# A change to a kernel

A Trainium2 kernel in Tile. Each change is traced through the code before it is run; then its result is given, and at the end why.

## The inputs

From the reference program:

~~~python
D_MODEL = 2048
BATCH = 1
SEQ = 1024
DEPTH = 1
N_MIXERS = 4
MIX_WIDTH = D_MODEL
RMS_EPS = 1e-6
NEG_INF = -1e30
S5_GROUP = 16
S5_GROUPS = MIX_WIDTH // S5_GROUP
S5_STATE = 64
S5_DT_MIN = 1e-3
S5_DT_MAX = 1e-1
DIFF_HEADS = 16
DIFF_HEAD_DIM = MIX_WIDTH // (2 * DIFF_HEADS)
Q_BLOCK = 128
MOBA_HEADS = 16
MOBA_HEAD_DIM = MIX_WIDTH // MOBA_HEADS
MOBA_BLOCK = 256
MOBA_TOPK = 3
MOBA_Q_CHUNK = 16
SWA_Q_HEADS = 32
SWA_KV_HEADS = 4
SWA_HEAD_DIM = MIX_WIDTH // SWA_Q_HEADS
SWA_WINDOW = 128
kernel_name = 'hybrid_s5_diff_moba_swa_trunk'
_drawn_inputs = setup_inputs
def setup_inputs(seed: int = 0) -> dict:
    key = jax.random.key(seed)
    ks = jax.random.split(key, 32)
    f32 = jnp.float32
    d, e = D_MODEL, MIX_WIDTH
    n_a, n_b, n_c, n_d = (_n_layers_of(0), _n_layers_of(1), _n_layers_of(2), _n_layers_of(3))
    g, p, c = S5_GROUPS, S5_STATE, S5_GROUP
    def nrm(k, shape, scale):
        return jax.random.normal(k, shape, f32) * scale
    swa_cols = SWA_Q_HEADS * SWA_HEAD_DIM + 2 * SWA_KV_HEADS * SWA_HEAD_DIM + e
    n_idx = jnp.arange(p, dtype=f32)
    return {
        'x': nrm(ks[0], (BATCH, SEQ, d), 1.0),
        'pre_norm': 1.0 + nrm(ks[1], (DEPTH, d), 0.02),
        'post_norm': 1.0 + nrm(ks[2], (DEPTH, d), 0.02),
        's5_w_in': nrm(ks[3], (n_a, d, 2 * e), d ** -0.5),
        's5_a_re': -0.5 + nrm(ks[4], (n_a, g, p), 0.01),
        's5_a_im': math.pi * n_idx + nrm(ks[5], (n_a, g, p), 0.01),
        's5_log_dt': jax.random.uniform(ks[6], (n_a, g), f32, math.log(S5_DT_MIN), math.log(S5_DT_MAX)),
        's5_b_re': nrm(ks[7], (n_a, g, p, c), (2 * c) ** -0.5),
        's5_b_im': nrm(ks[8], (n_a, g, p, c), (2 * c) ** -0.5),
        's5_c_re': nrm(ks[9], (n_a, g, c, p), 0.5),
        's5_c_im': nrm(ks[10], (n_a, g, c, p), 0.5),
        's5_d': nrm(ks[11], (n_a, e), 1.0),
        's5_w_glu': nrm(ks[12], (n_a, e, e), e ** -0.5),
        's5_b_glu': nrm(ks[13], (n_a, e), 0.01),
        's5_w_out': nrm(ks[14], (n_a, e, d), e ** -0.5),
        'diff_w_in': nrm(ks[15], (n_b, d, 4 * e), d ** -0.5),
        'diff_lq1': nrm(ks[16], (n_b, DIFF_HEAD_DIM), 0.1),
        'diff_lk1': nrm(ks[17], (n_b, DIFF_HEAD_DIM), 0.1),
        'diff_lq2': nrm(ks[18], (n_b, DIFF_HEAD_DIM), 0.1),
        'diff_lk2': nrm(ks[19], (n_b, DIFF_HEAD_DIM), 0.1),
        'diff_subln': 1.0 + nrm(ks[20], (n_b, 2 * DIFF_HEAD_DIM), 0.02),
        'diff_w_out': nrm(ks[21], (n_b, e, d), e ** -0.5),
        'moba_w_in': nrm(ks[22], (n_c, d, 4 * e), d ** -0.5),
        'moba_w_out': nrm(ks[23], (n_c, e, d), e ** -0.5),
        'swa_w_in': nrm(ks[24], (n_d, d, swa_cols), d ** -0.5),
        'swa_sinks': nrm(ks[25], (n_d, SWA_Q_HEADS), 0.5),
        'swa_w_out': nrm(ks[26], (n_d, e, d), e ** -0.5),
    }
def setup_inputs(seed=0):
    import zlib
    import numpy as np
    out = dict(_drawn_inputs(seed))
    spreads = {}
    factors = {'post_norm': 3.904, 's5_a_re': 8.0, 's5_b_glu': 8.0}
    for name, (base, spread) in spreads.items():
        noise = np.random.default_rng([zlib.crc32(name.encode()), seed]).standard_normal(out[name].shape)
        drawn = base * np.exp(spread * noise) if base else spread * noise
        out[name] = jnp.asarray(drawn.astype(out[name].dtype))
    for name, factor in factors.items():
        out[name] = (out[name] * factor).astype(out[name].dtype)
    return out
~~~

## The kernel

This version passes the check below.

~~~python
import math
from collections import deque
from contextlib import ExitStack
import concourse.bass as bass
import concourse.tile as tile
from concourse import mybir
from concourse._compat import with_exitstack
F32 = mybir.dt.float32
F32R = mybir.dt.float32r
I32 = mybir.dt.int32
AF = mybir.ActivationFunctionType
OP = mybir.AluOpType
AX = mybir.AxisListType
EPS = 1e-6
NS = 8
NK = 128
GC = 16
NP = 64
MAGIC = 1.5 * 2.0 ** 23
def _poly(op, v, out, z, coefs):
    op(v.tensor_scalar, out, z, coefs[0], coefs[1], op0=OP.mult, op1=OP.add)
    for c in coefs[2:]:
        op(v.tensor_tensor, out, out, z, op=OP.mult)
        op(v.tensor_scalar, out, out, c, None, op0=OP.add)
def _exp(op, v, pool, out, x, shape):
    xc = pool.tile(shape, F32, name="ex_x")
    n = pool.tile(shape, F32, name="ex_n")
    r = pool.tile(shape, F32, name="ex_r")
    p = pool.tile(shape, F32, name="ex_p")
    e = pool.tile(shape, I32, name="ex_e")
    op(v.tensor_scalar, xc, x, -87.0, 88.0, op0=OP.max, op1=OP.min)
    op(v.tensor_scalar, n, xc, 1.44269504088896341, MAGIC, op0=OP.mult, op1=OP.add)
    op(v.tensor_scalar, n, n, -MAGIC, None, op0=OP.add)
    op(v.scalar_tensor_tensor, r, n, -0.693359375, xc, op0=OP.mult, op1=OP.add)
    op(v.scalar_tensor_tensor, r, n, 2.12194440e-4, r, op0=OP.mult, op1=OP.add)
    _poly(op, v, p, r, [1.9875691500e-4, 1.3981999507e-3, 8.3334519073e-3, 4.1665795894e-2,
                        1.6666665459e-1, 5.0000001201e-1])
    op(v.tensor_tensor, p, p, r, op=OP.mult)
    op(v.tensor_tensor, p, p, r, op=OP.mult)
    op(v.tensor_tensor, p, p, r, op=OP.add)
    op(v.tensor_scalar, p, p, 1.0, None, op0=OP.add)
    op(v.tensor_scalar, e, n, 127.0, 2.0 ** 23, op0=OP.add, op1=OP.mult)
    op(v.tensor_tensor, out, p, e.bitcast(F32), op=OP.mult)
def _rsqrt(nc, pool, dst, var, tag, n=1):
    v = nc.vector
    r = pool.tile([128, n], F32, name=tag + "_r")
    t = pool.tile([128, n], F32, name=tag + "_t")
    nc.scalar.activation(r, var, AF.Sqrt)
    v.reciprocal(r, r)
    v.tensor_tensor(t, r, r, op=OP.mult)
    v.tensor_tensor(t, t, var, op=OP.mult)
    v.tensor_scalar(t, t, -0.5, 1.5, op0=OP.mult, op1=OP.add)
    v.tensor_tensor(dst, r, t, op=OP.mult)
@with_exitstack
def s5_trunk_kernel(ctx: ExitStack, tc: tile.TileContext, x, pre_norm, post_norm, w_in, a_re, a_im,
                    log_dt, b_re, b_im, c_re, c_im, d_skip, w_glu, b_glu, w_out, out):
    nc = tc.nc
    v, act, pe = nc.vector, nc.scalar, nc.tensor
    D = x.shape[2]
    KT = D // 128
    G = D // GC
    HB = G // 4
    E2 = 2 * D
    x, out = x[0], out[0]
    w_in, w_glu, w_out = w_in[0], w_glu[0], w_out[0]
    consts = ctx.enter_context(tc.tile_pool(name="consts", bufs=1))
    actp = ctx.enter_context(tc.tile_pool(name="acts", bufs=4 * KT))
    wp = ctx.enter_context(tc.tile_pool(name="weights", bufs=3))
    ev = ctx.enter_context(tc.tile_pool(name="evac", bufs=3))
    ps = ctx.enter_context(tc.tile_pool(name="psum", bufs=4, space=bass.MemoryType.PSUM))
    dram = ctx.enter_context(tc.tile_pool(name="scratch", bufs=1, space=bass.MemoryType.DRAM))
    ctx.enter_context(tc.manual_schedule())
    def bank(tag):
        return ps.tile([128, 512], F32, tag=tag, name="ps_" + tag)
    pieces = []
    units = [(0, (0,)), (1, (0,)), (0, (1,)), (1, (1,))] + [(t, (0, 1)) for t in range(2, 2 * KT)]
    for t, _ in units:
        for k0 in range(0, KT, 4):
            pieces.append(("in", t, k0))
    for half in range(2):
        for n in range(D // 512):
            for kt in range(KT):
                pieces.append(("glu", n, kt))
        for n in range(D // 512):
            for kt in range(KT):
                pieces.append(("out", n, kt))
    last = len(pieces) - KT
    raw_t, hi_t, lo_t = {}, {}, {}
    def rows_cg(w, kt, c0):
        n = w.shape[1]
        return bass.AP(tensor=w.tensor, offset=w.offset + kt * 128 * n + c0,
                       ap=[[n, GC], [GC * n, 8], [1, 512]])
    def load_piece(i, ahead=False):
        if i >= len(pieces) or i >= last and not ahead:
            return
        kind, a, b = pieces[i]
        r = wp.tile([128, 512], F32, name="w_raw") if i < last else ev.tile([128, 512], F32, name="ev")
        raw_t[i] = r
        if kind == "in":
            src = w_in[b * 128:(b + 4) * 128, a * 128:(a + 1) * 128].rearrange("(k p) n -> p k n", p=128)
            nc.sync.dma_start(r.rearrange("p (k n) -> p k n", k=4), src)
        else:
            nc.sync.dma_start(r, rows_cg(w_glu if kind == "glu" else w_out, b, a * 512))
    def split_piece(i):
        if i >= len(pieces) or i not in raw_t:
            return
        r = raw_t.pop(i)
        if i >= last:
            h, l = actp.tile([128, 512], F32R, name="act"), actp.tile([128, 512], F32R, name="act")
        else:
            h, l = wp.tile([128, 512], F32R, name="w_hi"), wp.tile([128, 512], F32R, name="w_lo")
        if pieces[i][0] == "out":
            rv, hv, lv = r, h, l
        else:
            rv = r.rearrange("p (j g c) -> p j c g", j=4, c=GC)
            hv = h.rearrange("p (j c g) -> p j c g", j=4, c=GC)
            lv = l.rearrange("p (j c g) -> p j c g", j=4, c=GC)
        act.activation(hv, rv, AF.Copy)
        v.tensor_tensor(lv, rv, hv.bitcast(F32), op=OP.subtract)
        hi_t[i], lo_t[i] = h, l
    ident = consts.tile([128, 128], F32)
    kio = consts.tile([128, 128], F32)
    cmask = consts.tile([128, GC], F32)
    sgn = consts.tile([128, 1], F32)
    hpi = consts.tile([128, 1], F32)
    nc.gpsimd.iota(kio, pattern=[[1, 128]], base=0, channel_multiplier=-1,
                   allow_small_or_imprecise_dtypes=True)
    v.tensor_scalar(ident, kio, 0.0, None, op0=OP.is_equal)
    nc.gpsimd.iota(kio, pattern=[[1, 128]], base=0, channel_multiplier=0,
                   allow_small_or_imprecise_dtypes=True)
    v.tensor_tensor(cmask, ident[:, 0:16], ident[:, 32:48], op=OP.add)
    v.tensor_tensor(cmask, cmask, ident[:, 64:80], op=OP.add)
    v.tensor_tensor(cmask, cmask, ident[:, 96:112], op=OP.add)
    v.memset(sgn[0:64], 1.0)
    v.memset(sgn[64:128], -1.0)
    v.memset(hpi, math.pi / 2)
    gain = consts.tile([128, KT], F32)
    bhalf = consts.tile([128, KT], F32)
    dcol = consts.tile([128, HB], F32)
    tab2 = consts.tile([128, 3, G // 2], F32)
    tab_d = dram.tile([128, HB, 264], F32, name="tab_d")
    pw_d = dram.tile([8, G, 2, NP], F32, name="pw_d")
    bb_d = dram.tile([GC, G, 2, NP], F32, name="bb_d")
    u_d = [dram.tile([NS, GC, 8, NK], F32, name=f"u_d{t}") for t in range(KT)]
    g_d = [dram.tile([NS, GC, 8, NK], F32, name=f"g_d{t}") for t in range(KT)]
    z_d = [dram.tile([2, 128, 512], F32, name=f"z_d{t}") for t in range(KT)]
    NHP = 3
    hp_d = [dram.tile([128, 2, 128], F32, name=f"hp_d{i}") for i in range(NHP)]
    xk = x.rearrange("(k s) d -> s k d", s=NS)
    NQ = KT // 4
    p0 = ExitStack()
    keep = p0.enter_context(tc.tile_pool(name="keep", bufs=1))
    p0s = ExitStack()
    sm = p0s.enter_context(tc.tile_pool(name="small", bufs=1))
    ldt = sm.tile([G, 1], F32, name="ldt")
    lr = sm.tile([G, NP], F32, name="lr")
    li = sm.tile([G, NP], F32, name="li")
    gtmp = sm.tile([2 * KT, 128], F32, name="gtmp")
    dtmp = sm.tile([HB, 4, 32], F32, name="dtmp")
    rstd = sm.tile([128, NS], F32, name="rstd")
    var = sm.tile([128, NS], F32, name="var")
    ssq = sm.tile([128, NS, NQ], F32, name="ssq")
    act.activation(rstd[:, 0:1], hpi, AF.Sqrt)
    nc.gpsimd.dma_start(gtmp[:KT], pre_norm[0].rearrange("(k p) -> k p", p=128))
    nc.gpsimd.dma_start(gtmp[KT:], b_glu[0].rearrange("(k p) -> k p", p=128))
    v.memset(dtmp, 0.0)
    nc.gpsimd.dma_start(dtmp[:, :, :GC], d_skip[0].rearrange("(h j c) -> h j c", j=4, c=GC))
    hT = {}
    dg = {}
    xa = {}
    for s in range(4):
        for c in range(NQ):
            t = actp.tile([128, 512], F32, name="act")
            nc.sync.dma_start(t, xk[s][:, c * 512:(c + 1) * 512])
            xa[s, c] = t
    load_piece(0)
    for t, src in ((ldt, log_dt.rearrange("a g -> g a")), (lr, a_re[0]), (li, a_im[0])):
        nc.sync.dma_start(t, src)
    load_piece(1)
    load_piece(2)
    for half in range(2):
        for kt in range(KT):
            hT[kt, half] = (actp.tile([128, 512], F32R, name="act"), actp.tile([128, 512], F32R, name="act"))
    p0x = ExitStack()
    xp = p0x.enter_context(tc.tile_pool(name="xload", bufs=4))
    def load_x(s):
        t = xp.tile([128, D], F32, name="x_t")
        nc.sync.dma_start(t, xk[s])
        for c in range(NQ):
            xa[s, c] = t[:, c * 512:(c + 1) * 512]
    sqa = ev.tile([128, 512], F32, name="ev_t", bufs=2)
    sqv = ev.tile([128, 512], F32, name="ev")
    def sq_x(s, c):
        if c % 2 == 0:
            act.activation(sqa, xa[s, c], AF.Square, accum_out=ssq[:, s, c:c + 1])
        else:
            v.scalar_tensor_tensor(sqv, xa[s, c], 1.0, xa[s, c], op0=OP.mult, op1=OP.mult,
                                   accum_out=ssq[:, s, c:c + 1])
    def rstd_x(s0, n):
        c = slice(s0, s0 + n)
        v.tensor_reduce(var[:, c], ssq[:, c], axis=AX.X, op=OP.add)
        v.tensor_scalar(var[:, c], var[:, c], 1.0 / D, EPS, op0=OP.mult, op1=OP.add)
        _rsqrt(nc, sm, rstd[:, c], var[:, c], "xr%d" % n, n)
        for s in range(s0, s0 + n):
            dg[s] = xp.tile([128, 128], F32, name="dg%d" % (s % 4), bufs=1)
            v.tensor_scalar(dg[s], ident, rstd[:, s:s + 1], None, op0=OP.mult)
    def trans_x(half, kt, bk=None, js=(0, 1, 2, 3)):
        if kt >= KT:
            return
        pb = bank("s") if bk is None else bk
        c, o = divmod(kt * 128, 512)
        for j in js:
            pe.matmul(pb[:, j * 128:(j + 1) * 128], lhsT=xa[4 * half + j, c][:, o:o + 128], rhs=dg[4 * half + j],
                      start=True, stop=True)
        if js[-1] < 3:
            return pb
        h, l = hT[kt, half]
        act.activation(h, pb, AF.Copy, scale=gain[:, kt:kt + 1])
        v.scalar_tensor_tensor(l, pb, gain[:, kt:kt + 1], h.bitcast(F32), op0=OP.mult, op1=OP.subtract)
    ops = deque()
    def fill(n):
        for _ in range(n):
            if ops:
                ops.popleft()()
    def chain(lst):
        def op(f, *a, **k):
            lst.append(lambda: f(*a, **k))
        return op
    def small(name):
        return sm.tile([G, NP], F32, name=name)
    def merge(a, b):
        while a or b:
            for q in (a, b):
                if q:
                    ops.append(q.popleft())
    op = chain(ops)
    dt = sm.tile([G, 1], F32, name="dt")
    _exp(op, v, sm, dt, ldt, [G, 1])
    mag, th, lrdt = small("mag"), small("th"), small("lrdt")
    op(v.tensor_scalar, th, li, dt, None, op0=OP.mult)
    op(v.tensor_scalar, lrdt, lr, dt, None, op0=OP.mult)
    qa, qb = deque(), deque()
    _exp(chain(qa), v, sm, mag, lrdt, [G, NP])
    op = chain(qb)
    n_, r_, z_ = small("n_"), small("r_"), small("z_")
    op(v.tensor_scalar, n_, th, 2.0 / math.pi, MAGIC, op0=OP.mult, op1=OP.add)
    op(v.tensor_scalar, n_, n_, -MAGIC, None, op0=OP.add)
    op(v.scalar_tensor_tensor, r_, n_, -1.5703125, th, op0=OP.mult, op1=OP.add)
    op(v.scalar_tensor_tensor, r_, n_, -4.837512969970703125e-4, r_, op0=OP.mult, op1=OP.add)
    op(v.scalar_tensor_tensor, r_, n_, -7.54978995489188e-8, r_, op0=OP.mult, op1=OP.add)
    op(v.tensor_tensor, z_, r_, r_, op=OP.mult)
    sn, cs = small("sn"), keep.tile([G, NP], F32, name="cs")
    _poly(op, v, sn, z_, [-1.9515295891e-4, 8.3321608736e-3, -1.6666654611e-1])
    op(v.tensor_tensor, sn, sn, z_, op=OP.mult)
    op(v.tensor_tensor, sn, sn, r_, op=OP.mult)
    op(v.tensor_tensor, sn, sn, r_, op=OP.add)
    merge(qa, qb)
    op = chain(qa)
    _poly(op, v, cs, z_, [2.443315711809948e-5, -1.388731625493765e-3, 4.166664568298827e-2])
    op(v.tensor_tensor, cs, cs, z_, op=OP.mult)
    op(v.tensor_scalar, cs, cs, -0.5, None, op0=OP.add)
    op(v.tensor_tensor, cs, cs, z_, op=OP.mult)
    op(v.tensor_scalar, cs, cs, 1.0, None, op0=OP.add)
    op = chain(qb)
    m_, am, cq, sq_ = small("m_"), small("am"), small("cq"), keep.tile([G, NP], F32, name="sq_")
    op(v.tensor_scalar, m_, n_, 0.25, MAGIC, op0=OP.mult, op1=OP.add)
    op(v.tensor_scalar, m_, m_, -MAGIC, None, op0=OP.add)
    op(v.scalar_tensor_tensor, m_, m_, -4.0, n_, op0=OP.mult, op1=OP.add)
    op(v.tensor_scalar, am, m_, -1.0, None, op0=OP.mult)
    op(v.tensor_tensor, am, am, m_, op=OP.max)
    op(v.tensor_scalar, cq, am, -1.0, 1.0, op0=OP.mult, op1=OP.add)
    op(v.tensor_scalar, sq_, am, -1.0, 2.0, op0=OP.mult, op1=OP.add)
    op(v.tensor_tensor, sq_, sq_, m_, op=OP.mult)
    merge(qa, qb)
    pw = keep.tile([G, 9, 2, NP], F32, name="pw")
    pr, pi = pw[:, :, 0], pw[:, :, 1]
    ta = sm.tile([G, 4, NP], F32, name="ta")
    tb = sm.tile([G, 4, NP], F32, name="tb")
    ab_r, ab_i = pr[:, 1], pi[:, 1]
    op = chain(ops)
    op(v.tensor_tensor, ta[:, 0], cs, cq, op=OP.mult)
    op(v.tensor_tensor, tb[:, 0], sn, sq_, op=OP.mult)
    op(v.tensor_tensor, ta[:, 1], sn, cq, op=OP.mult)
    op(v.tensor_tensor, tb[:, 1], cs, sq_, op=OP.mult)
    op(v.tensor_tensor, ta[:, 0], ta[:, 0], tb[:, 0], op=OP.subtract)
    op(v.tensor_tensor, ta[:, 1], ta[:, 1], tb[:, 1], op=OP.add)
    op(v.tensor_tensor, ab_r, ta[:, 0], mag, op=OP.mult)
    op(v.tensor_tensor, ab_i, ta[:, 1], mag, op=OP.mult)
    op = chain(qa)
    den, fr, fi, am1, t3, t4 = z_, sq_, cs, cq, lrdt, th
    op(v.tensor_tensor, den, lr, lr, op=OP.mult)
    op(v.tensor_tensor, t4, li, li, op=OP.mult)
    op(v.tensor_scalar, am1, ab_r, -1.0, None, op0=OP.add)
    op(v.tensor_tensor, den, den, t4, op=OP.add)
    op(v.tensor_tensor, t3, am1, lr, op=OP.mult)
    op(v.tensor_tensor, t4, ab_i, li, op=OP.mult)
    op(v.reciprocal, den, den)
    op(v.tensor_tensor, t3, t3, t4, op=OP.add)
    op(v.tensor_tensor, t4, am1, li, op=OP.mult)
    op(v.tensor_tensor, fr, t3, den, op=OP.mult)
    op(v.tensor_tensor, t3, ab_i, lr, op=OP.mult)
    op(v.tensor_tensor, t3, t3, t4, op=OP.subtract)
    op(v.tensor_tensor, fi, t3, den, op=OP.mult)
    ch = keep.tile([G, 3, NP], F32, name="ch")
    tau = sn
    op(v.tensor_tensor, am, mag, mag, op=OP.mult)
    op(v.tensor_scalar, tau, r_, 4.0 / math.pi, None, op0=OP.mult)
    op(v.tensor_tensor, am, am, am, op=OP.mult)
    op(v.tensor_scalar, m_, tau, MAGIC, -MAGIC, op0=OP.add, op1=OP.add)
    op(v.tensor_tensor, ch[:, 0], am, am, op=OP.mult)
    op(v.tensor_tensor, tau, tau, m_, op=OP.subtract)
    op(v.tensor_scalar, ch[:, 1], tau, 96.0, -96.0, op0=OP.add, op1=OP.add)
    op(v.tensor_tensor, ch[:, 2], tau, ch[:, 1], op=OP.subtract)
    op = chain(qb)
    op(v.memset, pr[:, 0], 1.0)
    op(v.memset, pi[:, 0], 0.0)
    for lo_, n in ((1, 1), (2, 2), (4, 4)):
        sa = slice(1, 1 + n)
        so = slice(1 + lo_, 1 + lo_ + n)
        br = pr[:, lo_:lo_ + 1].to_broadcast([G, n, NP])
        bi = pi[:, lo_:lo_ + 1].to_broadcast([G, n, NP])
        op(v.tensor_tensor, ta[:, :n], pr[:, sa], br, op=OP.mult)
        op(v.tensor_tensor, tb[:, :n], pi[:, sa], bi, op=OP.mult)
        op(v.tensor_tensor, pr[:, so], ta[:, :n], tb[:, :n], op=OP.subtract)
        op(v.tensor_tensor, ta[:, :n], pr[:, sa], bi, op=OP.mult)
        op(v.tensor_tensor, tb[:, :n], pi[:, sa], br, op=OP.mult)
        op(v.tensor_tensor, pi[:, so], ta[:, :n], tb[:, :n], op=OP.add)
    merge(qb, qa)
    def vec_gain():
        pb = bank("s")
        pe.transpose(pb[:, :2 * KT], gtmp, ident[:2 * KT, :2 * KT])
        v.tensor_copy(gain, pb[:, :KT])
    def vec_rest():
        bperm = sm.tile([2 * KT, 128], F32, name="bperm")
        v.tensor_copy(bperm.rearrange("k (c g) -> k c g", c=GC), gtmp.rearrange("k (g c) -> k c g", c=GC))
        pb = bank("s")
        pe.transpose(pb[:, :2 * KT], bperm, ident[:2 * KT, :2 * KT])
        v.tensor_scalar(bhalf, pb[:, KT:2 * KT], 0.5, None, op0=OP.mult)
        pb = bank("s")
        pe.transpose(pb[:, :HB], dtmp.rearrange("h j c -> h (j c)"), ident[:HB, :HB])
        v.tensor_copy(dcol, pb[:, :HB])
    x_done = []
    def prep():
        while ops:
            fill(3)
            yield
        while not x_done:
            yield
        vec_rest()
        p0x.close()
        p0s.close()
        p1 = ExitStack()
        big = p1.enter_context(tc.tile_pool(name="prep", bufs=1))
        craw = big.tile([G, GC, 2, NP], F32, name="tabA")
        brw = big.tile([G, 2, NP, GC], F32, name="tabB")
        nc.gpsimd.dma_start(craw[:, :, 0], c_re[0])
        nc.gpsimd.dma_start(craw[:, :, 1], c_im[0])
        nc.gpsimd.dma_start(brw[:, 0], b_re[0])
        nc.gpsimd.dma_start(brw[:, 1], b_im[0])
        nc.gpsimd.dma_start(pw_d.rearrange("t g f p -> g t (f p)"), pw[:, :8].rearrange("g t f p -> g t (f p)"))
        yield
        pb = bank("s")
        for i in range(3):
            pe.transpose(pb[:NP, i * G:(i + 1) * G], ch[:, i], ident[:G, :G])
        pv = pb[:NP, :3 * G].rearrange("p (i q a) -> p i q a", i=3, a=2)
        v.tensor_copy(tab2[:NP], pv[:, :, :, 0])
        v.tensor_copy(tab2[NP:], pv[:, :, :, 1])
        yield
        pst = big.tile([128, HB, 2, 4, 9], F32, name="st3")
        for f, p in enumerate((pr, pi)):
            po = pst[:, :, f].rearrange("p h g t -> p t h g")
            for t0 in range(0, 9, 4):
                nt = min(4, 9 - t0)
                pb = bank("s")
                for j in range(nt):
                    pe.transpose(pb[:NP, j * G:(j + 1) * G], p[:, t0 + j], ident[:G, :G])
                pv = pb[:NP, :nt * G].rearrange("p (t h g) -> p t h g", t=nt, g=4)
                act.activation(po[:NP, t0:t0 + nt], pv, AF.Copy)
                v.tensor_copy(po[NP:, t0:t0 + nt], pv)
                yield
        nc.gpsimd.dma_start(tab_d[:, :, 192:264], pst.rearrange("p h f g t -> p h (f g t)"))
        def transposed(src, st, scale):
            o = st.rearrange("p h g c -> p c h g")
            for c0 in range(0, GC, 4):
                pb = bank("s")
                for j in range(4):
                    pe.transpose(pb[:, j * G:(j + 1) * G], src(c0 + j), ident[:G, :G])
                pv = pb[:, :4 * G].rearrange("p (c h g) -> p c h g", c=4, g=4)
                act.activation(o[:, c0:c0 + 4], pv, AF.Copy, scale=scale)
                yield pv, slice(c0, c0 + 4)
        st = big.tile([128, HB, 2, 4, GC], F32, name="st12")
        o2 = st[:, :, 1].rearrange("p h g c -> p c h g")
        for pv, c in transposed(lambda c: craw[:, c].rearrange("g a p -> g (a p)"), st[:, :, 0], sgn):
            v.tensor_scalar(o2[0:64, c], pv[64:128], -1.0, None, op0=OP.mult)
            v.tensor_scalar(o2[64:128, c], pv[0:64], -1.0, None, op0=OP.mult)
            yield
        nc.gpsimd.dma_start(tab_d[:, :, 0:128], st.rearrange("p h f g c -> p h (f g c)"))
        bb = big.tile([G, GC, 2, NP], F32, name="tabA")
        bsw = brw.rearrange("g a p c -> g a c p")
        frb = fr[:, None, :].to_broadcast([G, 8, NP])
        fib = fi[:, None, :].to_broadcast([G, 8, NP])
        for c0 in (0, 8):
            sl = slice(c0, c0 + 8)
            for o, a, b, op in ((0, 0, 1, OP.subtract), (1, 1, 0, OP.add)):
                t1 = ev.tile([128, 512], F32, name="ev_t", bufs=2).rearrange("g (c p) -> g c p", c=8)[:G]
                t2 = ev.tile([128, 512], F32, name="ev").rearrange("g (c p) -> g c p", c=8)[:G]
                v.tensor_tensor(t1, bsw[:, a, sl], frb, op=OP.mult)
                v.tensor_tensor(t2, bsw[:, b, sl], fib, op=OP.mult)
                yield
                v.tensor_tensor(bb[:, sl, o], t1, t2, op=op)
                yield
        nc.gpsimd.dma_start(bb_d.rearrange("c g f p -> g c (f p)"), bb.rearrange("g c a p -> g c (a p)"))
        st = big.tile([128, HB, 4, GC], F32, name="st3")
        yield
        yield
        for _ in transposed(lambda c: bb[:, c].rearrange("g a p -> g (a p)"), st, 1.0):
            yield
        nc.gpsimd.dma_start(tab_d[:, :, 128:192], st.rearrange("p h g c -> p h (g c)"))
        zpad = ev.tile([128, 128], F32, name="ev_t", bufs=2)
        v.memset(zpad, 0.0)
        for i in range(NHP):
            nc.gpsimd.dma_start(hp_d[i][:, 0], zpad)
        p1.close()
        p0.close()
        yield
    s5s = ExitStack()
    s5 = None
    S_b = []
    def s5_begin():
        nonlocal s5
        s5 = s5s.enter_context(tc.tile_pool(name="s5", bufs=1))
        t = s5.tile([128, 4, NK], F32, name="S")
        v.memset(t, 0.0)
        S_b.append(t)
    C0 = math.sqrt(2.0 / math.pi)
    rot = [128, 2, 2, NK]
    def s5_steps(h):
        st = {}
        blk, o = divmod(h, 2)
        def tab():
            st["t"] = s5.tile([128, 264], F32, name="tab", bufs=2)
            nc.sync.dma_start(st["t"], tab_d[:, h])
        def tab_in():
            n = G * 2 * NP
            st["P"] = s5.tile([128, 4, 2, NP], F32, name="pw")
            st["B"] = s5.tile([128, 4, 2, NP], F32, name="bb")
            a = pw_d[0, 4 * h]
            nc.sync.dma_start(st["P"].rearrange("p g f n -> p (g f n)"),
                              bass.AP(tensor=a.tensor, offset=a.offset, ap=[[n, 8], [0, GC], [1, 512]]))
            a = bb_d[0, 4 * h]
            nc.sync.dma_start(st["B"].rearrange("p g f n -> p (g f n)"),
                              bass.AP(tensor=a.tensor, offset=a.offset, ap=[[0, 8], [n, GC], [1, 512]]))
        def out_coef(part):
            t = st["t"]
            def cf(i):
                return t[:, 192 + 36 * i:228 + 36 * i].rearrange("p (g t) -> p g t", g=4)[:, :, :, None] \
                    .to_broadcast([128, 4, 9, GC])
            def fld(f):
                return t[:, 64 * f:64 * f + 64].rearrange("p (g c) -> p g c", g=4)[:, :, None, :] \
                    .to_broadcast([128, 4, 9, GC])
            if part == 0:
                st["Q"] = s5.tile([128, 4, 9, GC], F32, name="Q", bufs=2)
                v.tensor_tensor(st["Q"], cf(0), fld(0), op=OP.mult)
            elif part == 1:
                st["tmp"] = s5.tile([128, 4, 9, GC], F32, name="otmp")
                v.tensor_tensor(st["tmp"], cf(1), fld(1), op=OP.mult)
            else:
                v.tensor_tensor(st["Q"], st["Q"], st["tmp"], op=OP.add)
        def in_coef(part):
            P, B = st["P"], st["B"]
            shp = [128, 4, 2, NP]
            if part == 0:
                st["wa"] = s5.tile(shp, F32, name="rotcb")
                v.tensor_tensor(st["wa"], P[:, :, 0:1].to_broadcast(shp), B, op=OP.mult)
            elif part == 1:
                st["wb"] = s5.tile(shp, F32, name="rotsb")
                v.tensor_tensor(st["wb"], P[:, :, 1:2].to_broadcast(shp), B, op=OP.mult)
            else:
                W = st["W1"] = s5.tile([128, 4, 2, NP], F32, name="W1", bufs=2)
                v.tensor_tensor(W[:, :, 0], st["wa"][:, :, 0], st["wb"][:, :, 1], op=OP.subtract)
                v.tensor_tensor(W[:, :, 1], st["wa"][:, :, 1], st["wb"][:, :, 0], op=OP.add)
        def phase(i):
            if i == 0:
                st["w"] = s5.tile([128, 2, NK], F32, name="ph_w")
                st["m"] = s5.tile([128, 2, NK], F32, name="ph_m")
            w, m = st["w"], st["m"]
            if i < 2:
                q = 2 * h + i
                f1 = tab2[:, 1, q:q + 1]
                v.tensor_scalar(m[:, i], kio, f1, MAGIC, op0=OP.mult, op1=OP.add)
                v.tensor_scalar(m[:, i], m[:, i], -MAGIC, None, op0=OP.add)
                v.scalar_tensor_tensor(w[:, i], kio, f1, m[:, i], op0=OP.mult, op1=OP.subtract)
                v.scalar_tensor_tensor(w[:, i], kio, tab2[:, 2, q:q + 1], w[:, i], op0=OP.mult, op1=OP.add)
            else:
                v.tensor_scalar(m, w, -0.25, -0.25, op0=OP.is_lt, op1=OP.add)
                v.tensor_tensor(m, m, w, op=OP.add)
        def sincos():
            w, m = st["w"], st["m"]
            c = s5.tile([128, 2, NK], F32, name="cos", bufs=2)
            s = s5.tile([128, 2, NK], F32, name="sin", bufs=2)
            act.activation(w, w, AF.Abs)
            act.activation(m, m, AF.Abs)
            act.activation(c, w, AF.Sin, bias=hpi, scale=-2.0 * math.pi)
            act.activation(s, m, AF.Sin, bias=hpi, scale=-2.0 * math.pi)
            st["cb"] = c[:, None].to_broadcast(rot)
            st["sb"] = s[:, None].to_broadcast(rot)
        def build():
            pb = st["Hp"] = bank("s")
            for g in range(4):
                pe.matmul(pb[32 * g:32 * g + 32, :128], lhsT=st["t"][:, 128 + 16 * g:128 + 16 * g + 32],
                          rhs=st["Q"][:, g, :8].rearrange("p t c -> p (t c)"), start=True, stop=True,
                          tile_position=(0, 32 * g))
        def evac():
            hs = st["hs"] = s5.tile([128, 128], F32, name="H")
            act.activation(hs[:, GC:], st["Hp"][:, GC:128], AF.Copy)
            v.scalar_tensor_tensor(hs[:, :GC], cmask, dcol[:, h:h + 1], st["Hp"][:, :GC], op0=OP.mult, op1=OP.add)
            hp = hp_d[h % NHP]
            nc.gpsimd.dma_start(hp[:, 1], hs)
            t = st["T"] = s5.tile([128, 4, 128], F32, name="T", bufs=2)
            for g in range(4):
                a = hp[32 * g:32 * g + GC].rearrange("c a b -> c (a b)")
                nc.gpsimd.dma_start(t[:, g], bass.AP(tensor=a.tensor, offset=a.offset + 16,
                                                     ap=[[16, 8], [256, 16], [1, 128]]))
        def load_u():
            st["U"] = s5.tile([128, 4, NK], F32, name="U", bufs=2)
            nc.sync.dma_start(st["U"], u_d[blk].rearrange("s c g k -> (s c) g k")[:, 4 * o:4 * o + 4])
        def chunk_in():
            pb = bank("s")
            pv = st["pv"] = pb.rearrange("p (h i k) -> p h i k", h=2, i=2)
            for hh in range(2):
                for i in range(2):
                    for par in range(2):
                        pe.matmul(pv[64 * par:64 * par + 64, hh, i],
                                  lhsT=st["W1"][:, 2 * i + par, hh],
                                  rhs=st["U"][:, 2 * i + par], start=True, stop=True, tile_position=(0, 64 * par))
        def times(src, which):
            st["A" if which == "cb" else "B"] = s5.tile(rot, F32, name="rot" + which)
            v.tensor_tensor(st["A" if which == "cb" else "B"], st[src], st[which], op=OP.mult)
        def unrot():
            V = st["V"] = s5.tile(rot, F32, name="rotV")
            v.tensor_tensor(V[:, 0], st["A"][:, 0], st["B"][:, 1], op=OP.add)
            v.tensor_tensor(V[:, 1], st["A"][:, 1], st["B"][:, 0], op=OP.subtract)
        def scan():
            X = st["X"] = s5.tile(rot, F32, name="rotX")
            for i in range(2):
                r8 = tab2[:, 0, 2 * h + i:2 * h + i + 1].to_broadcast([128, NK])
                for hh in range(2):
                    v.tensor_tensor_scan(X[:, hh, i], r8, st["V"][:, hh, i], 0.0, op0=OP.mult, op1=OP.add)
        def state(par):
            S = S_b[0].rearrange("p (i a) k -> p a i k", a=2)
            n = NK - 1
            sl = slice(64 * par, 64 * par + 64)
            A, B = st["A"], st["B"]
            v.tensor_tensor(S[0:64, par, :, 1:], A[sl, 0, :, :n], B[sl, 1, :, :n], op=OP.subtract)
            v.tensor_tensor(S[64:128, par, :, 1:], A[sl, 1, :, :n], B[sl, 0, :, :n], op=OP.add)
        def output():
            pb = st["y"] = bank("s")
            py = pb.rearrange("p (g k) -> p g k", g=4)
            for g in range(4):
                pe.matmul(py[:, g], lhsT=st["T"][:, g], rhs=st["U"][:, g], start=True, stop=False)
                pe.matmul(py[:, g], lhsT=st["Q"][:, g, 1:].rearrange("p t c -> p (t c)"), rhs=S_b[0][:, g],
                          start=False, stop=True)
        def gelu(i):
            y = st["y"]
            if i == 0:
                t = st["gt"] = s5.tile([128, 512], F32, name="gel_t")
                act.activation(t, y, AF.Square)
                act.activation(t, t, AF.Copy, scale=C0 * 0.044715, bias=C0)
            elif i == 1:
                v.tensor_tensor(st["gt"], st["gt"], y, op=OP.mult)
            elif i == 2:
                act.activation(st["gt"], st["gt"], AF.Tanh)
            else:
                g = s5.tile([128, 512], F32, name="gel_g", bufs=2)
                v.scalar_tensor_tensor(g, st["gt"], 1.0, y, op0=OP.add, op1=OP.mult)
                nc.gpsimd.dma_start(g_d[blk].rearrange("s c g k -> (s c) g k")[:, 4 * o:4 * o + 4],
                                    g.rearrange("p (g k) -> p g k", g=4))
        return [(0, tab, ()), (1, tab_in, ()), (8, in_coef, (0,)), (9, in_coef, (1,)), (10, in_coef, (2,)),
                (12, phase, (0,)), (13, phase, (1,)), (14, phase, (2,)),
                (15, out_coef, (0,)), (16, out_coef, (1,)), (17, out_coef, (2,)), (18, sincos, ()),
                (22, build, ()), (26, evac, ()), (34, load_u, ()), (44, chunk_in, ()),
                (48, times, ("pv", "cb")), (49, times, ("pv", "sb")), (50, unrot, ()), (51, scan, ()),
                (52, times, ("X", "cb")), (53, times, ("X", "sb")), (54, state, (0,)), (55, state, (1,)),
                (62, output, ()), (65, gelu, (0,)), (67, gelu, (1,)), (68, gelu, (2,)), (70, gelu, (3,))]
    TICK = 26
    thunks = {}
    def at(slot, f, *a):
        thunks.setdefault(slot, []).append((f, a))
    def plan(start):
        at(start, s5_begin)
        for h in range(HB):
            for off, f, a in s5_steps(h):
                at(start + TICK * h + off, f, *a)
    slot = [0]
    bg = [prep()]
    def advance(n):
        for _ in range(n):
            if bg[0] is not None and slot[0] >= BG0:
                if next(bg[0], 0) == 0:
                    bg[0] = None
                    plan(slot[0] + 14)
            for f, a in thunks.pop(slot[0], []):
                f(*a)
            slot[0] += 1
    def flush():
        while bg[0] is not None or thunks:
            advance(1)
    BG0 = KT
    PI = [0]
    LA, SA = 3, 2
    def begin_piece():
        i = PI[0]
        PI[0] += 1
        load_piece(i + LA)
        split_piece(i + SA)
        return hi_t.pop(i), lo_t.pop(i)
    gact = {}
    def load_g(half, kt, pool=ev):
        r = pool.tile([128, 512], F32, name="ev")
        q = nc.sync if half == 0 else nc.gpsimd
        q.dma_start(r.rearrange("p (s k) -> p s k", s=4),
                    g_d[kt].rearrange("s c g k -> (c g) s k")[:, 4 * half:4 * half + 4])
        return r
    def split_g(half, kt, r):
        h, l = actp.tile([128, 512], F32R, name="act"), actp.tile([128, 512], F32R, name="act")
        act.activation(h, r, AF.Copy)
        v.tensor_tensor(l, r, h.bitcast(F32), op=OP.subtract)
        gact[kt, half] = (h, l)
    pending = deque()
    evw = {}
    def evac_unit(t, h, p, i):
        if t < KT:
            o = ev.tile([128, 4, NK], F32, name="ev")
            act.activation(o[:, ::-1], p.rearrange("p (s k) -> p s k", s=4), AF.Copy)
            dst = u_d[t].rearrange("s c g k -> (c g) s k")[:, 4 * (1 - h):4 * (1 - h) + 4]
            nc.sync.dma_start(dst, o)
        elif i == 0:
            w = evw[h] = ev.tile([128, 512], F32, name="ev_t", bufs=2)
            act.activation(w, p, AF.Tanh, scale=0.5)
        else:
            o = ev.tile([128, 512], F32, name="ev")
            v.scalar_tensor_tensor(o, evw[h], 1.0, p, op0=OP.add, op1=OP.mult)
            (nc.sync if t < 2 * KT - 2 else nc.gpsimd).dma_start(z_d[t - KT][h], o)
    for s in range(2):
        for c in range(NQ):
            sq_x(s, c)
    rstd_x(0, 2)
    vec_gain()
    NE = min(7, KT)
    pp0 = {0: bank("d")}
    first = [trans_x(0, k, None if k < 4 else bank("d"), (0, 1)) for k in range(NE)]
    for s in (2, 3):
        for c in range(NQ):
            sq_x(s, c)
        rstd_x(s, 1)
        if s == 3:
            split_piece(0)
        for k in range(NE):
            trans_x(0, k, first[k], (s,))
    split_piece(1)
    hooks = {}
    def hook(ui, kt, f, *a):
        hooks.setdefault((ui, kt), []).append((f, a))
    for i in range(4 * NQ):
        hook(0, i * KT // (4 * NQ), sq_x, 4 + i // NQ, i % NQ)
    hook(1, 0, rstd_x, 4, 4)
    for k in range(4):
        hook(1, KT - 4 + k, trans_x, 1, k)
    xload = {0: (4,), 1: (5,), 2: (6,), 3: (7,)} if KT == 16 else {0: (4, 5, 6, 7)}
    for ui, (t, halves) in enumerate(units):
        pp = {h: bank("d") for h in halves} if ui else pp0
        lastz = ui == len(units) - 1
        for k0 in range(0, KT, 4):
            i = PI[0]
            wh, wl = begin_piece()
            for s in xload.get(i, ()):
                load_x(s)
            for j in range(4):
                kt = k0 + j
                js = slice(j * 128, (j + 1) * 128)
                tg = [(pp[h], hT[kt, h][0], hT[kt, h][1]) for h in halves]
                for o, xh, xl in tg:
                    pe.matmul(o, lhsT=wh[:, js], rhs=xh, start=kt == 0, stop=False)
                for o, xh, xl in tg:
                    pe.matmul(o, lhsT=wh[:, js], rhs=xl, start=False, stop=False)
                for o, xh, xl in tg:
                    pe.matmul(o, lhsT=wl[:, js], rhs=xh, start=False, stop=kt == KT - 1)
                if ui == 0:
                    trans_x(0, kt + NE)
                if ui == 2:
                    trans_x(1, kt + 4)
                for f, a in hooks.get((ui, kt), ()):
                    f(*a)
                if ui == 2 and kt == KT - 1:
                    x_done.append(1)
                advance(len(halves))
                for _ in range(len(halves)):
                    if pending and pending[0][0] <= slot[0]:
                        evac_unit(*pending.popleft()[1])
                if lastz:
                    split_g(0, kt, graw[kt])
        for i in range(1 if t < KT else 2):
            for h in pp:
                pending.append((slot[0] + 4 + 2 * i, (t, h, pp[h], i)))
        if KT < 16 or lastz:
            while pending:
                evac_unit(*pending.popleft()[1])
        if ui == len(units) - 2:
            flush()
            s5s.close()
            fin = ctx.enter_context(tc.tile_pool(name="fin", bufs=1))
            pgain = fin.tile([128, D], F32, name="pgain")
            nc.gpsimd.dma_start(pgain, bass.AP(tensor=post_norm.tensor, offset=post_norm.offset, ap=[[0, 128], [1, D]]))
            gp = ExitStack()
            gpool = gp.enter_context(tc.tile_pool(name="graw", bufs=KT))
            graw = [load_g(0, kt, gpool) for kt in range(KT)]
    gp.close()
    NC = D // 512
    ok = out.rearrange("(k s) d -> s k d", s=NS)
    front, back = deque(), deque()
    groups = [0]
    def step(kt):
        if front:
            front.popleft()()
        elif back:
            back.popleft()()
    def ahead(n, load, use):
        got = {}
        def item(i):
            if i < n:
                got[i] = load(i)
            if i >= 2:
                use(i - 2, got.pop(i - 2))
        for i in range(n + 2):
            back.append(lambda i=i: item(i))
    def banks():
        groups[0] += 1
        return [bank("ds"[groups[0] % 2]) for _ in range(4)]
    def load_z(half, m, zt):
        zt[m] = fin.tile([128, 512], F32, name="zl", bufs=2)
        nc.gpsimd.dma_start(zt[m], z_d[m][half])
    def glu_evac(half, m, p, yact, zt):
        st = []
        def gate():
            z = zt[m]
            q = ev.tile([128, 512], F32, name="ev_t", bufs=2)
            st.append(q)
            f = fin.tile([128, 512], F32, name="gf")
            act.activation(q, p, AF.Tanh, scale=0.25, bias=bhalf[:, m:m + 1])
            gh, gl = gact[m, half]
            v.tensor_tensor(f, gh.bitcast(F32), gl.bitcast(F32), op=OP.add)
            v.scalar_tensor_tensor(q, q, 1.0, z, op0=OP.add, op1=OP.mult)
            if m % 4 < 2:
                load_z(half, m + 2, zt)
            v.tensor_tensor(q, q, f, op=OP.mult)
        def split():
            q = st[0]
            h, l = actp.tile([128, 512], F32R, name="act"), actp.tile([128, 512], F32R, name="act")
            act.activation(h, q, AF.Copy)
            v.tensor_tensor(l, q, h.bitcast(F32), op=OP.subtract)
            yact[m] = (h, l)
        return [gate, split]
    def out_evac(n, s, p, Y, ysum):
        cs_ = slice(n * 512, (n + 1) * 512)
        j = ev.tile([128, 512], F32, name="ev_t", bufs=2)
        act.activation(j, p, AF.Square, accum_out=ysum[:, s, n:n + 1])
        v.tensor_tensor(Y[:, s, cs_], p, pgain[:, cs_], op=OP.mult)
    def out_scale(s0, n, ysum, yr):
        sl = slice(s0, s0 + n)
        yv = fin.tile([128, n], F32, name="yv%d" % n)
        v.tensor_reduce(yv, ysum[:, sl], axis=AX.X, op=OP.add)
        v.tensor_scalar(yv, yv, 1.0 / (64.0 * D), EPS, op0=OP.mult, op1=OP.add)
        _rsqrt(nc, fin, yr[:, sl], yv, "yr%d" % n, n)
        v.tensor_scalar(yr[:, sl], yr[:, sl], 0.125, None, op0=OP.mult)
    def out_x(half, s, n):
        xr = ev.tile([128, 512], F32, name="ev") if n % 2 or half == 0 else fin.tile([128, 512], F32, name="zl", bufs=2)
        (nc.gpsimd if half == 0 else nc.sync).dma_start(xr, xk[4 * half + s][:, n * 512:(n + 1) * 512])
        return xr
    def out_final(half, s, n, Y, yr, xr):
        cs_ = slice(n * 512, (n + 1) * 512)
        v.scalar_tensor_tensor(Y[:, s, cs_], Y[:, s, cs_], yr[:, s:s + 1], xr, op0=OP.mult, op1=OP.add)
        (nc.gpsimd if half == 0 else act).dma_start(ok[4 * half + s][:, cs_], Y[:, s, cs_])
    for half in range(2):
        yact = {}
        for n in range(NC):
            pp = banks()
            zt = {}
            for kt in range(KT):
                wh, wl = begin_piece()
                gh, gl = gact[kt, half]
                for j in range(4):
                    js = slice(j * 128, (j + 1) * 128)
                    pe.matmul(pp[j], lhsT=wh[:, js], rhs=gh, start=kt == 0, stop=False)
                    pe.matmul(pp[j], lhsT=wh[:, js], rhs=gl, start=False, stop=False)
                    pe.matmul(pp[j], lhsT=wl[:, js], rhs=gh, start=False, stop=kt == KT - 1)
                step(kt)
                if kt >= KT - 2:
                    load_z(half, 4 * n + kt - (KT - 2), zt)
            for j in range(4):
                front.extend(glu_evac(half, 4 * n + j, pp[j], yact, zt))
        if KT < 8:
            while front:
                front.popleft()()
        if half == 0:
            ahead(KT, lambda kt: load_g(1, kt), lambda kt, r: split_g(1, kt, r))
        ysum = fin.tile([128, 4, NC], F32, name="ysum", bufs=2)
        yr = fin.tile([128, 4], F32, name="yr", bufs=2)
        if half == 0:
            finY = ctx.enter_context(tc.tile_pool(name="finY", bufs=1))
        Y = finY.tile([128, 4, D], F32, name="Y")
        for n in range(NC):
            pp = banks()
            if half == 1 and n == NC - 1:
                break
            for kt in range(KT):
                wh, wl = begin_piece()
                yh, yl = yact[kt]
                if half == 1 and n == NC - 2:
                    load_piece(last + kt, True)
                    split_piece(last + kt - 2)
                for s in range(4):
                    ss = slice(s * 128, (s + 1) * 128)
                    pe.matmul(pp[s], lhsT=yh[:, ss], rhs=wh, start=kt == 0, stop=False)
                    pe.matmul(pp[s], lhsT=yh[:, ss], rhs=wl, start=False, stop=False)
                    pe.matmul(pp[s], lhsT=yl[:, ss], rhs=wh, start=False, stop=kt == KT - 1)
                step(kt)
            for s in range(4):
                front.append(lambda n=n, s=s, p=pp[s], Y=Y, ys=ysum: out_evac(n, s, p, Y, ys))
        if half == 0:
            back.append(lambda ys=ysum, yr=yr: out_scale(0, 4, ys, yr))
            ahead(4 * NC, lambda i: out_x(0, i // NC, i % NC),
                  lambda i, xr, Y=Y, yr=yr: out_final(0, i // NC, i % NC, Y, yr, xr))
    n = NC - 1
    ws = []
    for s in range(4):
        ss = slice(s * 128, (s + 1) * 128)
        xr = {}
        for kt in range(KT):
            if s == 0:
                if NC == 1:
                    load_piece(last + kt, True)
                split_piece(last + kt + min(2, KT - 1 - kt) if NC > 1 else last + kt)
                ws.append((hi_t.pop(last + kt), lo_t.pop(last + kt)))
            wh, wl = ws[kt]
            yh, yl = yact[kt]
            pe.matmul(pp[s], lhsT=yh[:, ss], rhs=wh, start=kt == 0, stop=False)
            pe.matmul(pp[s], lhsT=yh[:, ss], rhs=wl, start=False, stop=False)
            pe.matmul(pp[s], lhsT=yl[:, ss], rhs=wh, start=False, stop=kt == KT - 1)
            step(kt)
            if kt == KT // 2:
                for c in range(NC):
                    xr[c] = out_x(1, s, c)
        while front:
            front.popleft()()
        out_evac(n, s, pp[s], Y, ysum)
        out_scale(s, 1, ysum, yr)
        for c in range(NC):
            out_final(1, s, c, Y, yr, xr[c])
_INS = ['x', 'pre_norm', 'post_norm', 's5_w_in', 's5_a_re', 's5_a_im', 's5_log_dt', 's5_b_re', 's5_b_im',
        's5_c_re', 's5_c_im', 's5_d', 's5_w_glu', 's5_b_glu', 's5_w_out']
def kernel(**inputs):
    import numpy as np
    import concourse.bacc as bacc
    from concourse.bass_utils import run_bass_kernel_spmd
    nc = bacc.Bacc("TRN2", target_bir_lowering=False, num_devices=1)
    arrays, args = {}, []
    for name in _INS:
        a = np.ascontiguousarray(inputs[name])
        arrays[f"in_{name}_dram"] = a
        args.append(nc.dram_tensor(f"in_{name}_dram", a.shape, mybir.dt.from_np(a.dtype), kind="ExternalInput").ap())
    shape = tuple(inputs['x'].shape)
    args.append(nc.dram_tensor("out_0_dram", shape, F32, kind="ExternalOutput").ap())
    with tile.TileContext(nc) as tc:
        s5_trunk_kernel(tc, *args)
    r = run_bass_kernel_spmd(nc, [arrays], core_ids=[0])
    return r.results[0]["out_0_dram"]
~~~

## The check

Each version is built for the chip and then run in the instruction-level simulator with its race detector on. The run must end, and the outputs must be finite and agree with the reference within bounds. A version can fail by a data race, a semaphore race, a deadlock, NaN or inf, wrong values, a read of memory that it has not written, or a refusal by the build. The simulator fills memory that was never written with NaN and refuses most reads of bytes that still belong to an earlier tile. Tile gives a tile its slot at its first write; tiles of one tag take their slots in the order in which the code first writes them, while other ready work may be reordered; a deadlock over slots is found when the kernel is built.

## Change 1, to the kernel above

~~~diff
--- before.py
+++ after.py
@@ -641,18 +641,15 @@
             o = ev.tile([128, 512], F32, name="ev")
             v.scalar_tensor_tensor(o, evw[h], 1.0, p, op0=OP.add, op1=OP.mult)
             (nc.sync if t < 2 * KT - 2 else nc.gpsimd).dma_start(z_d[t - KT][h], o)
-    for s in range(2):
-        for c in range(NQ):
-            sq_x(s, c)
-    rstd_x(0, 2)
-    vec_gain()
     NE = min(7, KT)
     pp0 = {0: bank("d")}
-    first = [trans_x(0, k, None if k < 4 else bank("d"), (0, 1)) for k in range(NE)]
-    for s in (2, 3):
+    first = [bank("s" if k < 4 else "d") for k in range(NE)]
+    for s in range(4):
         for c in range(NQ):
             sq_x(s, c)
         rstd_x(s, 1)
+        if s == 1:
+            vec_gain()
         if s == 3:
             split_piece(0)
         for k in range(NE):
~~~

### Trace

1. Diff, in order:
- The loop `for s in range(2)` with its `sq_x` calls, `rstd_x(0, 2)` and the early `vec_gain()` are removed. This touches `ssq`, `var`, `rstd`, tags `xr2_r`/`xr2_t`, `dg0`, `dg1`, `gain` and one PSUM tile of tag "s".
- `first` becomes a list of bare banks, "s" for k<4 and "d" for k=4..6, instead of results of `trans_x(..., (0, 1))`.
- The loop `for s in (2, 3)` becomes `for s in range(4)`, with `rstd_x(s, 1)` each trip.
- `vec_gain()` now runs inside the loop, at `s == 1`, after `rstd_x(1, 1)`.

2. Statistics. For s=0, `sq_x(0, 0..3)` fills `ssq[:, 0, 0:4]` and `rstd_x(0, 1)` reduces `ssq[:, 0:1]` into `var[:, 0:1]`, then writes `rstd[:, 0:1]` and `dg[0]`. Trips 1, 2 and 3 do the same on their own columns. The early `act.activation(rstd[:, 0:1], hpi, AF.Sqrt)` writes column 0 first and is overwritten, as before. The tags `xr1_r` and `xr1_t` were already used for s=2, 3 and serve four trips now; each trip's last reader, `v.tensor_tensor(dst, r, t, ...)`, precedes the next trip's writes. `dg%d` gives four distinct tags. Are all rows ready before use? `dg[s]` is written in `rstd_x` before `trans_x(..., (s,))` reads it. Closed. `xr2` vanishes, so space does not grow.

3. Partial transposes. `trans_x(0, k, first[k], (0,))` has `js[-1] < 3`, so it issues one matmul into columns 0:128 and returns. Trips 1 and 2 fill 128:256 and 256:384; trip 3 fills 384:512 and then evacuates. Each matmul has `start=True`. The Trainium skill's PSUM page says this clears bits over the bank but not data, and nothing accumulates here, so earlier columns survive. Closed.

4. Bank count. The pool has `bufs=4` and the tags are "s" and "d": 4+4 = 8 banks. "d": `pp0[0]` plus `first[4..6]` = 4 tiles. `pp0[0]` is first written in unit 0, after `first[4..6]`, and the four fit together. "s": `first[0..3]` = 4 tiles, the whole tag.

5. Who holds the "s" slots when `vec_gain` runs? At s=0 the loop `for k in range(NE)` writes `first[0]`, `first[1]`, `first[2]`, `first[3]`. Those are first writes, so all four slots are taken at the end of trip 0. At s=1, `vec_gain()` calls `pb = bank("s")` and `pe.transpose(pb[:, :2 * KT], gtmp, ...)`: a fifth "s" tile, which needs a slot released by one of the four.

6. When is `first[0]` released? Its last accesses come at s=3: the matmul for j=3, then `act.activation(h, pb, AF.Copy, scale=gain[:, kt:kt + 1])` and the `scalar_tensor_tensor` that reads `pb` and `gain`. The same holds for `first[1..3]`. No access in trips 1 or 2 frees any of them.

7. Could reordering free a slot, with the s=3 work overtaking the transpose? Those readers take `gain` as operand, and the only writer of `gain` is `v.tensor_copy(gain, pb[:, :KT])` in `vec_gain`, which reads the fifth tile. So the cycle is: transpose into the fifth "s" tile → needs release of a `first[k]`, k<4 → needs its evacuation → needs `gain` → needs `tensor_copy` → needs the transpose. The cycle is in data and slots, independent of queue order. In code order on PE there is a second cycle: the s=3 matmuls stand behind the waiting transpose.

8. Might `vec_gain` get a slot before `first[3]` under a different reading of slot order? With slots given at first write, trip 0 precedes `vec_gain` in code order, and tiles of one tag keep that order. With slots given at the `bank("s")` call, the four in the list still come first. Both readings give the cycle.

9. The former order: `vec_gain()` wrote the first "s" tile, and its `tensor_copy` freed it with no dependence on `gain`. Then `first[0..3]` took the four slots, the last reusing a slot if needed. The removed lines carried that ordering.

10. Remaining places. `split_piece(0)` at s=3 and `split_piece(1)` are unchanged; `sqa` and `sqv` are scratch with the same tags. `trans_x(0, kt + NE)` in unit 0 takes "s" tiles only after the first four would be evacuated. `hook(1, 0, rstd_x, 4, 4)` uses `xr4`. No further fault.

11. Weighing: the arithmetic and partial writes are sound, and one fault stands. It is certain on every schedule and sits in slot allocation, so the build should report a deadlock at the transpose in `vec_gain` before any value is computed.

Verdict before the run: it deadlocks (chance of passing: 2 in 100).

### Result

The version deadlocked.

~~~text
DeadlockException: Deadlock detected!
Tile ps_s_349 (needed by I-350, InstMatmult from kernel.py::331) is waiting for a slot of tag 's' of pool 'psum' (bufs=4); all of that tag's slots are held by ps_s_303, ps_s_304, ps_s_305, ps_s_306.
Tile w_raw_427 (needed by I-428, InstDMACopy from kernel.py::101) is waiting for a slot of tag 'w_raw' (without tag= or offset=, a tile's tag is its name) of pool 'weights' (bufs=3); all of that tag's slots are held by w_raw_197, w_raw_202, w_raw_204.
If the tiles on a line above must be live at the same time, raise bufs= for their tag or give some of them another tag.
  line 870, in kernel: with tile.TileContext(nc) as tc:
~~~

## Trying a fix

Steps 5 to 7 found this fault: ps_s_349 is the tile of `vec_gain`, and ps_s_303 to ps_s_306 are `first[0..3]`, which fill bufs=4. The w_raw_427 line follows from it. The repair must run `vec_gain` before the first partial transpose.

~~~diff
--- before.py
+++ after.py
@@ -649,5 +649,5 @@
             sq_x(s, c)
         rstd_x(s, 1)
-        if s == 1:
+        if s == 0:
             vec_gain()
         if s == 3:
~~~

At s=0 the tile of `vec_gain` is the first "s" tile written, and its copy into `gain` frees it without needing any evacuation. `first[0..3]` then take three free slots and the released one. The banks stay at eight and no space is added. The four trips reuse `xr1_r` and `xr1_t` with each last reader ahead of the next write. A hidden second slot fault is the small remaining risk. Chance of passing: 95 in 100.

The patched version passed the check.

The run confirms that moving `vec_gain()` to the first trip removes both waits; the patched version was not run on a chip. The patch cures the fault and gives up only the placing at s=1: the partial transposes of trip 0 now stand behind the `gain` transpose too. "The repair must run `vec_gain` before the first partial transpose" is too strong: writing its tile before the fourth "s" tile, say between k=2 and k=3, would also leave it a slot.

## Why change 1 failed

A PSUM slot is taken at a tile's first write, by the check's text, and released only after the tile's last accessor, which is how Tile generates releases. So a tile whose data an evacuation needs must find a slot before tiles waiting on that evacuation fill the tag. Before the change, `vec_gain()` ran whole before the first partial transposes, and its copy freed its slot whatever the later tiles waited for.

On a chip. The build stops while the instructions are being ordered, so no program exists and nothing reaches a chip.

The trace in hindsight. Steps 5 to 7 decided it, and the runs bear them out. Step 10 did not follow tag `w_raw`, which the message lists as also waiting. That wait was a follow-on and not a separate fault: `split_piece(0)` stands behind the stuck copy, and the patched version passed with no change to the weights pool. Step 8's doubt over when slots are given changes nothing, since both readings put the four tiles first. No step rested on left-out lines.

To carry over. When a change holds accumulation or partial-write PSUM tiles open across more loop trips, count the tiles of that tag first-written before they close, and check whether any later tile of the tag produces an operand that their evacuation reads, or, where an engine keeps code order, is written ahead of their remaining writes or reads on that engine.
